# Finer product ordering in the FFN output stage, a gpsimd-queue load for the weight sums, and reuse of FFN operand buffers in the final normalisation

A Trainium2 kernel in Tile, reviewed for correctness before it was run.

## The reference

~~~python
import jax, jax.numpy as jnp
from jax import lax
import numpy as np
D_MODEL = 1024
BATCH = 1
SEQ = 512
DEPTH = 2
DEC_BATCH = 8
DEC_SEQ = 16
PAST_LEN = 512
CHUNK = 64
LEFT_CHUNKS = 8
BAND_LEFT = LEFT_CHUNKS * CHUNK
BAND = BAND_LEFT + CHUNK
N_HEADS = 16
HEAD_DIM = D_MODEL // N_HEADS
CONV_WIDTH = 31
CONV_HIST = CONV_WIDTH - 1
FFN_HIDDEN = -(-8 * D_MODEL // (3 * 256)) * 256
REL_CLIP = 128
N_REL = 2 * REL_CLIP + 1
N_A_LAYERS = DEPTH // 2
N_B_LAYERS = DEPTH - N_A_LAYERS
EPS = 1e-6
NEG_INF = -1e30
kernel_name = "yoco_conformer_chunk_band_attention_stream_step"
def rms_norm(x, g):
    xf = x.astype(jnp.float32)
    y = xf * lax.rsqrt(jnp.mean(xf * xf, axis=-1, keepdims=True) + EPS)
    return (y * g.astype(jnp.float32)).astype(x.dtype)
def layer_norm(x, g, b):
    xf = x.astype(jnp.float32)
    mu = jnp.mean(xf, axis=-1, keepdims=True)
    var = jnp.mean(jnp.square(xf - mu), axis=-1, keepdims=True)
    y = (xf - mu) * lax.rsqrt(var + EPS)
    return (y * g.astype(jnp.float32) + b.astype(jnp.float32)).astype(x.dtype)
def swiglu_ffn(h, g, w_in, w_out):
    a, b = jnp.split(rms_norm(h, g) @ w_in, 2, axis=-1)
    return h + (jax.nn.silu(a) * b) @ w_out
def conv_module(h, hist, g, w_pw1, b_pw1, w_dw, b_dw, ln_g, ln_b, w_pw2, b_pw2):
    a, gate = jnp.split(rms_norm(h, g) @ w_pw1 + b_pw1, 2, axis=-1)
    glu = a * jax.nn.sigmoid(gate)
    full = jnp.concatenate([hist.astype(glu.dtype), glu], axis=1)
    y = lax.conv_general_dilated(
        full, w_dw[:, None, :].astype(full.dtype), window_strides=(1,), padding="VALID",
        dimension_numbers=("NWC", "WIO", "NWC"), feature_group_count=D_MODEL) + b_dw
    y = jax.nn.silu(layer_norm(y, ln_g, ln_b))
    return h + y @ w_pw2 + b_pw2, full[:, -CONV_HIST:]
def rel_bias_band(table, n_q, n_k, left):
    dist = jnp.arange(n_q)[:, None] + left - jnp.arange(n_k)[None, :]
    idx = jnp.clip(dist, -REL_CLIP, REL_CLIP) + REL_CLIP
    return table[:, idx].astype(jnp.float32)
def band_attention_prompt(q, k, v, table):
    B, T, H, Dh = q.shape
    nc = T // CHUNK
    scale = HEAD_DIM ** -0.5
    pad = ((0, 0), (BAND_LEFT, 0), (0, 0), (0, 0))
    kp = jnp.pad(k, pad)
    vp = jnp.pad(v, pad)
    bias = rel_bias_band(table, CHUNK, BAND, BAND_LEFT)
    q_chunks = q.reshape(B, nc, CHUNK, H, Dh).transpose(1, 0, 2, 3, 4)
    def one_chunk(args):
        c, q_blk = args
        start = c * CHUNK
        k_blk = lax.dynamic_slice_in_dim(kp, start, BAND, axis=1)
        v_blk = lax.dynamic_slice_in_dim(vp, start, BAND, axis=1)
        s = jnp.einsum("bqhd,bkhd->bhqk", q_blk, k_blk).astype(jnp.float32) * scale + bias
        valid = (start - BAND_LEFT + jnp.arange(BAND)) >= 0
        s = jnp.where(valid[None, None, None, :], s, NEG_INF)
        p = jax.nn.softmax(s, axis=-1).astype(v_blk.dtype)
        return jnp.einsum("bhqk,bkhd->bqhd", p, v_blk)
    out = lax.map(one_chunk, (jnp.arange(nc), q_chunks))
    return out.transpose(1, 0, 2, 3, 4).reshape(B, T, H * Dh)
def band_attention_sample(q, k_all, v_all, table):
    B, S, H, Dh = q.shape
    W = k_all.shape[1] - S
    scale = HEAD_DIM ** -0.5
    bias = rel_bias_band(table, S, W + S, W)
    s = jnp.einsum("bqhd,bkhd->bhqk", q, k_all).astype(jnp.float32) * scale + bias
    p = jax.nn.softmax(s, axis=-1).astype(v_all.dtype)
    return jnp.einsum("bhqk,bkhd->bqhd", p, v_all).reshape(B, S, H * Dh)
def run_trunk(x, conv_hist, past_k, past_v,
              norm_conv, w_pw1, b_pw1, w_dw, b_dw, ln_g, ln_b, w_pw2, b_pw2,
              norm_kv, w_kv, norm_attn, w_q, w_o, rel_bias,
              norm_ffn, w_ffn_in, w_ffn_out, norm_final):
    B, T, _ = x.shape
    h = x
    new_hist = []
    k = v = None
    for l in range(DEPTH):
        if l < N_A_LAYERS:
            h, st = conv_module(h, conv_hist[l], norm_conv[l], w_pw1[l], b_pw1[l], w_dw[l],
                                b_dw[l], ln_g[l], ln_b[l], w_pw2[l], b_pw2[l])
            new_hist.append(st)
        else:
            if l == N_A_LAYERS:
                k, v = jnp.split(rms_norm(h, norm_kv) @ w_kv, 2, axis=-1)
                k = k.reshape(B, T, N_HEADS, HEAD_DIM)
                v = v.reshape(B, T, N_HEADS, HEAD_DIM)
            j = l - N_A_LAYERS
            q = (rms_norm(h, norm_attn[j]) @ w_q[j]).reshape(B, T, N_HEADS, HEAD_DIM)
            if past_k is None:
                o = band_attention_prompt(q, k, v, rel_bias[j])
            else:
                o = band_attention_sample(q, jnp.concatenate([past_k.astype(k.dtype), k], axis=1),
                                          jnp.concatenate([past_v.astype(v.dtype), v], axis=1),
                                          rel_bias[j])
            h = h + o @ w_o[j]
        h = swiglu_ffn(h, norm_ffn[l], w_ffn_in[l], w_ffn_out[l])
    return rms_norm(h, norm_final), jnp.stack(new_hist, axis=0), k, v
def setup_inputs(seed: int = 0) -> dict:
    key = jax.random.key(seed)
    ks = jax.random.split(key, 32)
    D, F, HD = D_MODEL, FFN_HIDDEN, N_HEADS * HEAD_DIM
    cache_rows = min(BAND_LEFT, PAST_LEN)
    def nrm(k, shape, scale):
        return jax.random.normal(k, shape, jnp.float32) * scale
    return {
        "x_prompt": nrm(ks[0], (BATCH, SEQ, D), 1.0),
        "x_sample": nrm(ks[1], (DEC_BATCH, DEC_SEQ, D), 1.0),
        "cache_conv": nrm(ks[2], (N_A_LAYERS, DEC_BATCH, CONV_HIST, D), 0.5),
        "cache_k": nrm(ks[3], (DEC_BATCH, cache_rows, N_HEADS, HEAD_DIM), 1.0),
        "cache_v": nrm(ks[4], (DEC_BATCH, cache_rows, N_HEADS, HEAD_DIM), 1.0),
        "norm_conv": 1.0 + nrm(ks[5], (N_A_LAYERS, D), 0.01),
        "w_pw1": nrm(ks[6], (N_A_LAYERS, D, 2 * D), D ** -0.5),
        "b_pw1": nrm(ks[7], (N_A_LAYERS, 2 * D), 0.01),
        "w_dw": nrm(ks[8], (N_A_LAYERS, CONV_WIDTH, D), CONV_WIDTH ** -0.5),
        "b_dw": nrm(ks[9], (N_A_LAYERS, D), 0.01),
        "ln_g": 1.0 + nrm(ks[10], (N_A_LAYERS, D), 0.01),
        "ln_b": nrm(ks[11], (N_A_LAYERS, D), 0.01),
        "w_pw2": nrm(ks[12], (N_A_LAYERS, D, D), D ** -0.5),
        "b_pw2": nrm(ks[13], (N_A_LAYERS, D), 0.01),
        "norm_kv": 1.0 + nrm(ks[14], (D,), 0.01),
        "w_kv": nrm(ks[15], (D, 2 * HD), D ** -0.5),
        "norm_attn": 1.0 + nrm(ks[16], (N_B_LAYERS, D), 0.01),
        "w_q": nrm(ks[17], (N_B_LAYERS, D, HD), D ** -0.5),
        "w_o": nrm(ks[18], (N_B_LAYERS, HD, D), HD ** -0.5),
        "rel_bias": nrm(ks[19], (N_B_LAYERS, N_HEADS, N_REL), 0.2),
        "norm_ffn": 1.0 + nrm(ks[20], (DEPTH, D), 0.01),
        "w_ffn_in": nrm(ks[21], (DEPTH, D, 2 * F), D ** -0.5),
        "w_ffn_out": nrm(ks[22], (DEPTH, F, D), F ** -0.5),
        "norm_final": 1.0 + nrm(ks[23], (D,), 0.01),
    }
def reference(x_prompt, x_sample, cache_conv, cache_k, cache_v,
              norm_conv, w_pw1, b_pw1, w_dw, b_dw, ln_g, ln_b, w_pw2, b_pw2,
              norm_kv, w_kv, norm_attn, w_q, w_o, rel_bias,
              norm_ffn, w_ffn_in, w_ffn_out, norm_final):
    weights = (norm_conv, w_pw1, b_pw1, w_dw, b_dw, ln_g, ln_b, w_pw2, b_pw2,
               norm_kv, w_kv, norm_attn, w_q, w_o, rel_bias,
               norm_ffn, w_ffn_in, w_ffn_out, norm_final)
    B, T, _ = x_prompt.shape
    zero_hist = jnp.zeros((N_A_LAYERS, B, CONV_HIST, D_MODEL), x_prompt.dtype)
    y_prompt, conv_prompt, k_full, v_full = run_trunk(x_prompt, zero_hist, None, None, *weights)
    keep = min(BAND_LEFT, T)
    k_prompt = k_full[:, T - keep:]
    v_prompt = v_full[:, T - keep:]
    y_sample, conv_sample, k_sample, v_sample = run_trunk(x_sample, cache_conv, cache_k, cache_v, *weights)
    return (y_prompt, y_sample, conv_prompt, conv_sample, k_prompt, v_prompt, k_sample, v_sample)
_drawn_inputs = setup_inputs
def setup_inputs(seed=0):
    import zlib
    import numpy as np
    out = dict(_drawn_inputs(seed))
    spreads = {}
    factors = {'norm_conv': 5.064,
     'b_pw1': 5.259,
     'b_dw': 3.99,
     'ln_g': 7.641,
     'ln_b': 7.876,
     'b_pw2': 4.632,
     'norm_kv': 23.48,
     'norm_attn': 33.34,
     'rel_bias': 10.666,
     'norm_ffn': 6.19,
     'norm_final': 33.823,
     'cache_k': 4.098,
     'cache_v': 8.0}
    for name, (base, spread) in spreads.items():
        noise = np.random.default_rng([zlib.crc32(name.encode()), seed]).standard_normal(out[name].shape)
        drawn = base * np.exp(spread * noise) if base else spread * noise
        out[name] = __import__('jax').numpy.asarray(drawn.astype(out[name].dtype))
    for name, factor in factors.items():
        out[name] = (out[name] * factor).astype(out[name].dtype)
    return out
~~~

## The kernel before

This version passed the check below.

Parts that the change does not touch are left out, as marked.

~~~python
from contextlib import ExitStack
import concourse.bass as bass
import concourse.tile as tile
from concourse import mybir
from concourse._compat import with_exitstack
from concourse.masks import make_identity
F32 = mybir.dt.float32
F32R = mybir.dt.float32r
I32 = mybir.dt.int32
AF = mybir.ActivationFunctionType
ALU = mybir.AluOpType
PSUM = bass.MemoryType.PSUM
P = 128
D = 1024
KT = D // P
F = 2816
FT = F // P
H = 16
NP = H // 2
DH = 64
T = 512
NB = 8
SB = 16
W = 31
HIST = W - 1
SEG = HIST + SB
NSC = NB * SEG
NPC = HIST + T + 2
RELW = 384
NT = T + NB * SB
EPS = 1e-6
NEG = -1e30
GR = ((0, 256), (256, 384))
GS = ((0, 320), (320, 320))
FP = (8, 4)
HP = 2000
CUT, LCUT, SQCUT = 8, (5, 5), (1, 8)
PO = {2: 0, 4: 1}
# ... lines 39 to 41 left out
SQ = 'aaaaaaaa'
C01 = 4
NB1 = 2
CVT = 4
HA = T + NB * SB - 320 - NB * SB
NXA, NXB = NB * SEG + HIST + HA, HIST + 320
SSQ = 'avavavav'
SCUT = 8
CB, QB, KB = 8, 1, 1
NSTD = 3
NH = NT // 2
X11, X21, XT2, XT1, XT3, XT4, X22 = range(7)
NCH, CW = 3, 6
HIX = {X11: 0, X21: 1, XT1: 2, XT2: 3, XT3: 4, X22: 5, XT4: 6}
QORD = "50 a0 10 a1 20 51 11 60 30 21 70 61 31 40 52 71 12 22 41 62 32 53 72 13 23 42 63 33"
BO = "a0 s0 a1 s1 b0 b1 t0 p0 c0 t1 c1"
BL = "a0 s0 o2 a1 o2 s1 o2 t0 o2 b0 b1 o2 c0 t1 o2 c1 o2 p0 o2"
SSQ1 = 'ppapappp'
LNO = ((0, 1, 4, 5, 6, 2, 3, 7), (0, 1, 4, 2, 3, 5, 6, 7))
PLAN = ("a0 y x1 b0 b1 q0 dp1s0 c2 ds1p2 D3 C4 S3 q3 ds2 C5 E6 S4 A4 F6 B4 E7 S5 A5 F7 S6 A6 S7 "
        "A7 n0 B5 L7 B6 B7 s0 n1 w0 w1")
V_NCONV, V_BPW1, V_BDW, V_LNG, V_LNB, V_BPW2 = 0, 8, 24, 32, 40, 48
V_NKV, V_NATT, V_NFFN, V_NFIN, V_N = 56, 64, 72, 88, 96
V_DW, V_DW4, V_NDW = 0, KT * W, KT * W + KT * 32
@with_exitstack
def tile_trunk(ctx, tc, xT, vecs, hist, w_pw1, w_pw2, w_in0, w_out0, w_os0, w_in1, w_out1, w_os1,
               w_kq, w_v, w_o, rel, kc, vc, y_out, convp_out, convs_out, k_out, v_out):
    nc = tc.nc
    cst = ctx.enter_context(tc.tile_pool(name="cst", bufs=1))
    wp = ctx.enter_context(tc.tile_pool(name="wp", bufs=2))
    early = tps = ExitStack()
    xp = early.enter_context(tc.tile_pool(name="xp", bufs=1))
    w2 = early.enter_context(tc.tile_pool(name="w2", bufs=2, space=PSUM))
    uid = [0]
    gr = list(GS)
    tw = [320]
    sqt = ["sq", "acc", 1]
    mm = tps.enter_context(tc.tile_pool(name="mm0", bufs=4, space=PSUM))
    tp = tps.enter_context(tc.tile_pool(name="tp0", bufs=2))
# ... lines 81 to 83 left out
    def mmt(n=512):
        return mm.tile([P, n], F32, tag="mm", name=nm("mm"))
    def w2t():
        return w2.tile([P, 1024], F32, tag="w2", name=nm("w2"))
    h = cst.tile([P, KT, NT], F32, name="h", tag="h")
    def load_x(g):
        g0, n = gr[g]
        for k in range(0, KT, 4):
            nc.sync.dma_start(h[:, k:k + 4, g0:g0 + n], xT[g][:, k:k + 4, :])
    load_x(0)
    vec = cst.tile([P, V_N], F32, name="vec", tag="vec")
    nc.scalar.dma_start(vec, vecs[:, 0:V_N])
    ident = cst.tile([P, P], F32, name="ident", tag="ident")
    make_identity(nc, ident)
    mhalf = cst.tile([P, 4], F32, name="mhalf", tag="mhalf")
    nc.gpsimd.memset(mhalf, -0.5)
    onec = cst.tile([P, 1], F32, name="onec", tag="onec")
    nc.gpsimd.memset(onec, 1.0 / D)
    hb1 = cst.tile([P, 2 * KT], F32, name="hb1", tag="hb1")
# ... lines 103 to 106 left out
    def wsplit(src, k, n, parts=1, pool=0, cuts=1, gains=None):
        raw = wp.tile([P, 2048], F32, tag="raw", name=nm("raw"))
        hi = wp.tile([P, 2048], F32R, tag="whi", name=nm("whi"))
        lo = wp.tile([P, 2048], F32R, tag="wlo", name=nm("wlo"))
# ... lines 111 to 138 left out
    def new_xs(g):
        n = gr[g][1]
        return (xp.tile([P, KT, n], F32R, tag=f"xh{g}", name=nm("xh")),
                xp.tile([P, KT, n], F32R, tag=f"xl{g}", name=nm("xl")))
    def mm3(ps, wts, xs):
        last = len(wts) - 1
        for i, ((wh, wl), (xh, xl)) in enumerate(zip(wts, xs)):
# ... lines 146 to 148 left out
    def square(s, n, eng="a", q=None):
        if q is None:
            q = tp.tile([P, tw[0]], F32, tag=sqt[0], name=nm("sq"))
# ... lines 152 to 159 left out
    def colmean(st, pieces, n, cut, tag, eng=nc.gpsimd, accp=None):
# ... lines 161 to 163 left out
        for s in pieces[:cut]:
# ... lines 165 to 167 left out
            if acc is None:
                acc = accp or tp.tile([P, tw[0]], F32, tag=sqt[1], name=nm("acc"), bufs=sqt[2])
            eng.tensor_tensor(out=acc[:, :n], in0=prev, in1=s(), op=ALU.add)
            prev = acc[:, :n]
        if prev is not None:
            srcs.append(lambda: prev)
        srcs += pieces[cut:]
        w = len(srcs)
        for k, f in enumerate(srcs):
            s = f()
            for t, a in enumerate(tiles(n)):
                nc.tensor.matmul(st[:, 512 + t * w + k:513 + t * w + k], s[:, a:a + P],
                                 onec, start=True, stop=True)
        r = tp.tile([P, 4], F32, tag=tag, name=nm(tag))
        if w > 1:
            nc.vector.tensor_reduce(out=r[:, :nt],
                                    in_=st[:, 512:512 + nt * w].rearrange("p (t k) -> p t k", k=w),
                                    op=ALU.add, axis=mybir.AxisListType.X)
            return r, r[:, :nt]
        return r, st[:, 512:512 + nt]
    def spread(st, r, n):
        for t, a in enumerate(tiles(n)):
            nc.tensor.matmul(st[:, a:a + P], r[:, t:t + 1].to_broadcast([P, P]), ident,
                             start=True, stop=True)
        return st[:, :n]
    def rsqrt(y, v):
        u = tp.tile([P, 4], F32, tag="rsu", name=nm("rsu"))[:, :y.shape[-1]]
# ... lines 195 to 200 left out
            nc.vector.scalar_tensor_tensor(out=y, in0=u, scalar=1.5, in1=y, op0=ALU.add,
                                           op1=ALU.mult)
    def rstd_bc(pieces, n, engs=SQ, cut=CUT, r2=None, eng=nc.gpsimd, newton=False,
                accp=None, sqs=None):
        st = w2t()
        nt = len(tiles(n))
        r, v = colmean(st, [lambda s=s, e=e, i=i: square(s, n, e, sqs if sqs is None else sqs[:, i, :])
                         for i, (s, e) in enumerate(zip(pieces, engs))], n,
                       cut, "rst", eng, accp)
        nc.vector.tensor_scalar(out=r[:, :nt], in0=v, scalar1=EPS, scalar2=None,
                                op0=ALU.add)
        if r2 is None:
            r2 = tp.tile([P, 4], F32, tag="rst2", name=nm("rst2"))
        if newton:
            rsqrt(r2[:, :nt], r[:, :nt])
        else:
            nc.gpsimd.tensor_tensor(out=r2[:, :nt], in0=r[:, :nt], in1=mhalf[:, :nt], op=ALU.pow)
        return spread(st, r2, n), r2
    def hp(g, k):
        g0, n = gr[g]
        return h[:, k, g0:g0 + n]
    def rms(g, gain, engs=SQ, cut=CUT, eng=nc.gpsimd, hold=None):
        n = gr[g][1]
        bc, _ = rstd_bc([hp(g, k) for k in range(KT)], n, engs, cut, None, eng,
                        accp=hold and hold())
        xh, xl = new_xs(g)
        for k in range(KT):
            t = hold() if hold and k < 2 else tp.tile([P, tw[0]], F32, tag="n1", name=nm("n1"),
                                                       bufs=NB1)
            nc.vector.scalar_tensor_tensor(out=t[:, :n], in0=hp(g, k), scalar=col(gain, k),
                                           in1=bc, op0=ALU.mult, op1=ALU.mult)
            xsplit(t[:, :n], xh[:, k, :], xl[:, k, :])
        return xh, xl, None, None
    def rms_late(g, gain, engs=SQ, cut=CUT):
        n = gr[g][1]
        xh, xl = new_xs(g)
        for k in range(KT):
            src = hp(g, k)
            if gain is not None:
                t = tp.tile([P, tw[0]], F32, tag="n1", name=nm("n1"), bufs=NB1)
                nc.vector.tensor_scalar(out=t[:, :n], in0=src, scalar1=col(gain, k),
                                        scalar2=None, op0=ALU.mult)
                src = t[:, :n]
            xsplit(src, xh[:, k, :], xl[:, k, :])
        rt = cst.tile([P, 4], F32, tag=f"rt{g}", name=nm("rt"))
        with tc.high_priority(offset=HP):
            bc, _ = rstd_bc([hp(g, k) for k in range(KT)], n, engs, cut, rt,
                            nc.vector if g else nc.gpsimd)
        b = xp.tile([P, n], F32, tag=f"bc{g}", name=nm("bc"))
        nc.scalar.activation(out=b, in_=bc, func=AF.Copy)
        return xh, xl, b, rt
    def xk(x, ks):
        return [(x[0][:, k, :], x[1][:, k, :]) for k in ks]
    def ffn(l, w_in, w_out, w_os, tail, hf):
        nonlocal w2, mm, tp
        def fpool(name, bufs, **kw):
            return hf.enter_context(tc.tile_pool(name=f"{name}{l}", bufs=bufs, reuse_waits="tile",
                                                 **kw))
        xo = fpool("xo", 1)
        XH, XL = [None] * 7, [None] * 7
        def new_x(i):
            for t, v in ("H", XH), ("L", XL):
                v[i] = xo.tile([P, 4, NH], F32R, name=nm(f"X{t}{i}"), tag=f"X{t}{i}")
# ... lines 264 to 270 left out
        hpf = hs.enter_context(tc.tile_pool(name="hpf", bufs=1, reuse_waits="tile"))
# ... lines 272 to 274 left out
        def two(i, dt=F32R):
            return hpf.tile([P, 2, NH], dt, tag=f"d{i}", name=nm("hid"))
        def one(i, dt=F32R):
            return hpf.tile([P, NH], dt, tag=f"o{i}", name=nm("hid"))
# ... lines 279 to 284 left out
        def wraw():
            return wp.tile([P, 2048], F32, tag="raw", name=nm("raw"))
        wbig = [[wp.tile([P, 2048], F32R, tag="w" + t, name=nm("w" + t)) for t in ("hi", "lo")]
                for _ in range(2)]
        slots = [(wx.tile([P, 512], F32R, tag=f"shi{i}", name=nm("shi"), bufs=1),
                  wx.tile([P, 512], F32R, tag=f"slo{i}", name=nm("slo"), bufs=1), 0)
# ... lines 291 to 293 left out
        def slot():
            turn[0] += 1
            hi, lo, o = slots[(turn[0] - 1) % len(slots)]
            return (hi, lo), o
        def w_std(src, small):
            raw = wraw()
            if small:
                ws = [slot() for _ in range(3)]
                ws.append(([two(i).rearrange("p a n -> p (a n)") for i in (12, 13)], 0))
            else:
                ws = [slot() for _ in range(4)]
            for i in range(0, 2048, 1024):
                nc.sync.dma_start(raw[:, i:i + 1024], src[:, i:i + 1024])
                with tc.high_priority(offset=HP):
                    n = 512 if small else 1024
                    for j in range(i, i + 1024, n):
                        cut(*ws[j // 512], raw[:, j:j + n])
            return ws[1], ws[0], ws[2], ws[3]
        def w_seven(src, out=False):
            n = src.shape[-1] // 4
            raw, ws = wraw(), {}
            s1 = wx.tile([P, 512], F32, tag="s1", name=nm("s1"))[:, :n]
            nc.sync.dma_start(s1, src[:, 2 * n:3 * n])
            nc.sync.dma_start(raw[:, :4 * n], src)
            a12, a11, a21, a22 = (raw[:, n * i:n * i + n] for i in range(4))
            with tc.high_priority(offset=HP):
                nc.gpsimd.dma_start(s1, src[:, 3 * n:4 * n], accum_op=add)
                for x in ((XT1, X11, X21, XT2, X22, XT3, XT4) if out else
                          (X11, X21, XT2, XT1, XT3, XT4, X22)):
                    if x == XT2:
                        nc.vector.tensor_tensor(out=a21, in0=a11, in1=a21, op=add)
                        nc.vector.tensor_tensor(out=a11, in0=s1, in1=a11, op=add)
                    elif x == X22:
                        nc.vector.tensor_tensor(out=a12, in0=a12, in1=a11, op=add)
                    ws[x] = slot()
                    cut(*ws[x], {XT1: s1, X11: a11, X21: a12, XT2: a11, X22: a12, XT3: a21,
                                 XT4: a22}[x])
            return ws
        def product(pt, w, xs, first, o=0):
            (hi, lo), o0 = w
            for k, (xh, xl) in enumerate(xs):
                c = slice(o0 + k * P, o0 + k * P + P)
                for i, (wt, v) in enumerate(((hi[:, c], xh), (lo[:, c], xh), (hi[:, c], xl))):
                    nc.tensor.matmul(pt, wt, v, start=(first and k == i == 0),
                                     stop=(k == len(xs) - 1 and i == 2), skip_group_check=True)
        def xproduct(pt, w, x, first):
            product(pt, w, [(XH[x][:, k, :], XL[x][:, k, :]) for k in range(4)], first)
        def keep(tag, pt):
            t = tp.tile([P, NH], F32, tag=tag, name=nm(tag))
            with tc.high_priority(offset=HP):
                nc.scalar.activation(out=t, in_=pt, func=AF.Copy)
            return t
        def plus(t, pt):
            with tc.high_priority(offset=HP):
                nc.vector.tensor_tensor(out=t, in0=pt, in1=t, op=add)
        def silu(t, src):
            with tc.high_priority(offset=HP):
                nc.scalar.activation(out=t, in_=src, func=AF.Silu)
        def std(ws, half, sink):
            pa, pb = mmt()[:, :NH], mmt()[:, :NH]
            for k, x in enumerate(((X11, X21), (XT4, X22))[half]):
                xproduct(pa, ws[k], x, k == 0)
                xproduct(pb, ws[2 + k], x, k == 0)
            t = tp.tile([P, NH], F32, tag="t1", name=nm("t1"))
            silu(t, pa)
            sink(half, t, pb)
        def gate(out, a, b, neg):
# ... lines 361 to 366 left out
        def plain(hid):
            def sink(half, a, b):
                with tc.high_priority(offset=HP):
                    gate(a, a, b, True)
                    put(*[x[:, half, :] for x in hid], a)
            return sink
        def combined(HH, HL, kp, second, held, neg, early=None):
            def own(c, src):
                for H_, j in ((HH, 2 * HIX[c]), (HL, 2 * HIX[c] + 1)):
                    if kp == 0:
                        t = two(j)
# ... lines 378 to 381 left out
            def sink(half, a, b):
                if early is not None and half == 0:
                    t = early
                else:
                    tag = f"B{half}{int(second)}"
                    t = tp.tile([P, NH], F32, tag=tag, name=nm(tag), bufs=1)
                with tc.high_priority(offset=HP):
                    gate(t, a, b, neg)
                    if half == 0:
# ... lines 391 to 396 left out
                    else:
                        t1, b21, b12 = held
                        minus(t1, t1, t)
                        own(XT2, t1)
                        own(X22, t)
                        nc.vector.tensor_tensor(out=b12, in0=t, in1=b12, op=sub)
                        own(XT3, b12)
                        minus(b21, t1, b21)
                        own(XT4, b21)
            return sink
        def seven(src, sink, before):
            ws = w_seven(src)
            pa, pb = mmt()[:, :NH], mmt()[:, :NH]
            xproduct(pa, ws[X11], X11, True)
            t1 = keep("t1", pa)
            before(0)
            xproduct(pb, ws[X21], X21, True)
            plus(t1, pb)
            silu(t1, t1)
            before(1)
            xproduct(pa, ws[XT2], XT2, False)
            t2 = keep("t2", pa)
            pe = mmt()[:, :NH]
            xproduct(pe, ws[XT1], XT1, True)
            xproduct(pa, ws[XT3], XT3, False)
            t3 = keep("t3", pa)
            plus(t3, pe)
            def after(i):
                if i == 0:
                    xproduct(pa, ws[XT4], XT4, False)
                    sink(0, t1, pa)
                else:
                    xproduct(pe, ws[X22], X22, False)
                    plus(t2, pe)
                    silu(t2, t2)
                    sink(1, t2, t3)
            return after
        def out_chunk(c, HH, HL, after):
            ws, pts = {}, {}
            prod = {5: ("e", XT1, True, 1, 1), 1: ("a", X11, True, 0, 0),
                    2: ("b", X21, True, 0, 0), 6: ("a", XT2, False, 1, 0),
                    3: ("e", X22, False, 1, 0), 7: ("a", XT3, False, 1, 1),
                    4: ("a", XT4, False, 0, 1)}
            def go(i, u):
                if u not in ws:
                    o = (4 * c + u) * 12 * P
                    ws[u] = w_seven(w_os[:, o:o + 12 * P], True)
                b, x, first, half, row = prod[i]
                if first:
                    pts[b, u] = mmt()[:, :NH]
                pt = pts[b, u]
                product(pt, ws[u][x], list(zip(HH[x], HL[x])), first)
                hv = h[:, 2 * u + row, half * NH:half * NH + NH]
                with tc.high_priority(offset=HP):
                    nc.vector.tensor_tensor(out=hv, in0=hv, in1=pt, op=sub if row else add)
            for t in QORD.split():
                if t[0] == "a":
                    after(int(t[1]))
                else:
                    go(int(t[0]), int(t[1]))
            return lambda i: go((7, 4)[i], 3)
        def stats(half):
            bc, _ = rstd_bc([h[:, k, half * NH:half * NH + NH] for k in range(KT)], NH, SQ, 6, None,
                            (nc.gpsimd, nc.vector)[half], half == 1)
            nc.scalar.activation(out=bcw[half], in_=bc, func=AF.Copy)
        def xnorm(t, half, k0):
            for k in range(4):
                nc.vector.scalar_tensor_tensor(out=t[k],
                                               in0=h[:, k0 + k, half * NH:half * NH + NH],
                                               scalar=col(V_NFFN + l * KT, k0 + k),
                                               in1=bcw[half], op0=mult, op1=mult)
        def xput(x, t):
            for k in range(4):
                put(XH[x][:, k, :], XL[x][:, k, :], t[k])
        def xsub(out, a, b, neg=False):
            for k in range(4):
                if neg:
# ... lines 474 to 480 left out
        b11 = one(6, F32)
        with tc.high_priority(offset=HP):
            stats(0)
            xnorm(x11, 0, 0)
# ... lines 485 to 487 left out
        HH, HL = {}, {}
        helds = [[None] * 3, [None] * 3]
        sinks = [combined(HH, HL, jj // 2, jj % 2, helds[jj // 2], False,
                          b11 if jj == 2 else None)
                 for jj in range(NSTD)]
# ... lines 493 to 514 left out
        with tc.high_priority(offset=HP):
            xput(XT4, x21)
        def idle(i):
            pass
        after = idle
        for c in range(NCH):
            for jj in range(NSTD if c == 0 else 0, CW):
                if jj % 2 == 0:
                    held = [None] * 3
                if jj == NSTD and c == 0:
                    held = helds[1]
                after = seven(w_in[CW * c + jj], combined(HH, HL, jj // 2, jj % 2, held, True),
                              after)
            after = out_chunk(c, HH, HL, after)
            HH, HL = {}, {}
        hids = [(two(2 * jj), two(2 * jj + 1)) for jj in range(FT - NCH * CW)]
        for jj, hid in enumerate(hids):
            after = seven(w_in[NCH * CW + jj], plain(hid), after)
        after(0)
        after(1)
        done = []
        for m0 in (0, 4):
            raw, w = wraw(), wbig[m0 // 4]
            nc.sync.dma_start(raw.rearrange("p (m c) -> p m c", m=4),
                              w_out[m0:m0 + 4].rearrange("m p c -> p m c"))
            with tc.high_priority(offset=HP):
                for o in range(0, 2048, 1024):
                    cut(w, o, raw[:, o:o + 1024])
            done += [(m0 + i, [(w[0][:, b:b + P], w[1][:, b:b + P])
                               for b in range(512 * i, 512 * i + 512, P)]) for i in range(4)]
        for g0, n in tail:
            for m, w in done:
                pt = mmt()
                mm3(pt[:, :n], w, [[x.rearrange("p a n -> p (a n)")[:, g0:g0 + n] for x in t]
                                   for t in hids])
                with tc.high_priority(offset=HP):
                    nc.vector.tensor_tensor(out=h[:, m, g0:g0 + n], in0=pt[:, :n],
                                            in1=h[:, m, g0:g0 + n], op=add)
        hs.close()
    cv = early
    cp = cv.enter_context(tc.tile_pool(name="cp", bufs=1))
    dr = cv.enter_context(tc.tile_pool(name="dr", bufs=2, space=bass.MemoryType.DRAM))
    dwv = cp.tile([P, V_NDW], F32, name="dwv", tag="dwv")
    def load_hist(c0, c1):
        nc.sync.dma_start(gs[:, c0:c1], hist[:, c0:c1])
    def dcol(i):
        return dwv[:, i:i + 1]
    gall = cp.tile([P, KT, NSC + NPC], F32, name="gall", tag="gall")
    gs = gall[:, :, 0:NSC].rearrange("p k (s w) -> p k s w", w=SEG)
    gp = gall[:, :, NSC:]
    nc.gpsimd.memset(gp[:, :, 0:HIST], 0.0)
    nc.gpsimd.memset(gp[:, :, HIST + T:], 0.0)
    i4 = cst.tile([P, 32], F32, name="i4", tag="i4")
    nc.gpsimd.tensor_tensor(out=i4, in0=ident[:, 0:32], in1=ident[:, 32:64], op=ALU.add)
    for b in range(2, 4):
        nc.gpsimd.tensor_tensor(out=i4, in0=i4, in1=ident[:, 32 * b:32 * b + 32], op=ALU.add)
    y = [cp.tile([P, KT, NH], F32, name=f"y{g}", tag=f"y{g}") for g in range(2)]
    w00 = wsplit(w_pw1[0], 16, P, cuts=4, pool=PL1[0])
    with tc.high_priority(offset=2 * HP):
        xs = [rms(0, V_NCONV, SSQ, SCUT, nc.vector), None]
    load_hist(0, 2)
    w01 = wsplit(w_pw1[1], 16, P, cuts=C01, pool=PL1[1])
    nc.scalar.dma_start(dwv, vecs[:, V_N:])
    def w4t():
        return cp.tile([P, 1024], F32, tag="w4", name=nm("w4"), bufs=3)
    def glu(c, g, wh, wl, mid=None):
        glu_(c, g, wh, wl, mid)
        if g == 0:
            nc.sync.dma_start(convs_out[:, c], gs[:, c])
    def glu_(c, g, wh, wl, mid):
        n = gr[g][1]
        ps = []
        for ab in range(2):
            pt = mmt()
            mm3(pt[:, :n], [(wh[:, (ab * 8 + k) * P:(ab * 8 + k + 1) * P],
                             wl[:, (ab * 8 + k) * P:(ab * 8 + k + 1) * P]) for k in range(KT)],
                xk(xs[g], range(KT)))
            ps.append(pt[:, :n])
            if mid and ab == 0:
                mid()
        with tc.high_priority(offset=HP):
            t = tp.tile([P, tw[0]], F32, tag="t1", name=nm("t1"))
            nc.scalar.activation(out=t[:, :n], in_=ps[1], func=AF.Tanh, scale=0.5,
                                 bias=hb1[:, KT + c:KT + c + 1])
            a = tp.tile([P, tw[0]], F32, tag="t2", name=nm("t2"))
# ... lines 600 to 611 left out
    def to_y(c, o, n, src, **kw):
        for g in range(2):
            u, v = max(o, g * NH), min(o + n, g * NH + NH)
            if u < v:
                nc.scalar.activation(out=y[g][:, c, u - g * NH:v - g * NH], in_=src[:, u - o:v - o],
                                     **kw)
    def taps(c, part, j):
        if part:
            return gp[:, c, j:j + T]
# ... lines 621 to 638 left out
    def conv_pool(c):
        acc = cp.tile([P, T], F32, tag="ca", name=nm("ca"))
        for j in range(W):
            wj = dcol(V_DW + c * W + j)
            pr = acc if j == 0 else cp.tile([P, T], F32, tag="cvt", name=nm("cvt"), bufs=CVT)
# ... lines 644 to 655 left out
    def conv_shift(c, tag, c0, n, late=False):
        nt = NXA if tag == "a" else NXB
        sc = dr.tile([P, nt], F32, tag="s" + tag, name=nm("s" + tag), bufs=3)[:, 0:n]
        nc.sync.dma_start(sc, gall[:, c, c0:c0 + n])
        return (lambda: conv_read(sc, tag, n, nt)) if late else conv_read(sc, tag, n, nt)
    def conv_read(sc, tag, n, nt):
        x4 = cp.tile([P, 4, nt], F32, tag="x" + tag, name=nm("x" + tag), bufs=2)
        for s in range(4):
            nc.sync.dma_start(x4[32 * s:32 * s + 32, :, 0:n - s],
                              sc[:, s:n].rearrange("(q p) w -> p q w", q=4))
        return x4
    def conv_pe(c, part):
        w4, xa, xb = x4s[c]
        pt = mmt()
        n = {"S": NB * SB, "A": HA, "B": NH}[part]
        for tg in range(8):
            r = 96 if tg == 7 else P
            for q in range(4):
                if part == "S":
                    mv = xa[0:r, q, 0:NSC].rearrange("p (s w) -> p s w", w=SEG)
                    mv = mv[:, :, 4 * tg:4 * tg + SB]
                elif part == "A":
                    mv = xa[0:r, q, NSC + 4 * tg:NSC + 4 * tg + n]
                else:
                    mv = xb[0:r, q, 4 * tg:4 * tg + n]
                nc.tensor.matmul(pt[32 * q:32 * q + 32, 0:n], w4[0:r, 4 * tg + q, :], mv,
                                 start=(tg == 0), stop=(tg == 7))
        o = {"S": 0, "A": NB * SB, "B": NH}[part]
        to_y(c, o, n, pt, func=AF.Identity, bias=col(V_BDW, c))
    def conv_ln(g):
        n = gr[g][1]
        mu = w2t()
        order = LNO[g]
        r, v = colmean(mu, [lambda c=c: y[g][:, c, :] for c in order], n, LCUT[g], "mst")
        if v is not r:
            nc.vector.tensor_copy(r[:, :len(tiles(n))], v)
        spread(mu, r, n)
        for c in order:
            nc.vector.tensor_tensor(out=y[g][:, c, :], in0=y[g][:, c, :], in1=mu[:, :n],
                                    op=ALU.subtract)
        sq = xp.tile([P, KT, n], F32, tag="xl1", name=nm("sql"))
        bc, _ = rstd_bc([y[g][:, c, :] for c in order], n, SQ, SQCUT[g], sqs=sq)
        z = new_xs(g)
        with tc.high_priority(offset=HP * (1 - g)):
            for c in range(KT):
                yc = y[g][:, c, :]
                nc.vector.tensor_tensor(out=yc, in0=yc, in1=bc, op=ALU.mult)
                s = cp.tile([P, T], F32, tag="cvt", name=nm("cvt"), bufs=CVT)[:, :n]
                nc.scalar.activation(out=s, in_=yc, func=AF.Silu, scale=col(V_LNG, c),
# ... lines 705 to 707 left out
    def pw2(g, z):
        n = gr[g][1]
        for m2 in M2[g]:
# ... lines 711 to 715 left out
            for i in range(2):
                m = 2 * m2 + i
                pt = mmt()
                mm3(pt[:, :n], [(wh[:, (i * 8 + k) * P:(i * 8 + k + 1) * P],
                                 wl[:, (i * 8 + k) * P:(i * 8 + k + 1) * P]) for k in range(KT)],
                    xk(z, range(KT)))
                nc.vector.scalar_tensor_tensor(out=hp(g, m), in0=pt[:, :n], scalar=col(V_BPW2, m),
                                               in1=hp(g, m), op0=ALU.add, op1=ALU.add)
    zs, pws, x4s = {}, {0: w00, 1: w01}, {}
    def step(op, arg):
        c = int(arg[-1]) if arg else 0
        if op == "a":
            glu(c, 0, *pws[c])
        elif op == "b":
            glu(c, 1, *pws[c])
        elif op == "c":
            w = pws.get(c) or wsplit(w_pw1[c], 16, P, pool=PL1[c])
            pws[c + 1] = wsplit(w_pw1[c + 1], 16, P)
            load_hist(c, c + 1)
# ... lines 735 to 781 left out
    op_ = early.enter_context(tc.tile_pool(name="op", bufs=1, reuse_waits="tile"))
    xp = early.enter_context(tc.tile_pool(name="xp1", bufs=1, reuse_waits="tile"))
    w2 = early.enter_context(tc.tile_pool(name="w2c", bufs=2, space=PSUM, reuse_waits="tile"))
    mm = tps.enter_context(tc.tile_pool(name="mm3", bufs=4, space=PSUM, reuse_waits="tile"))
    tp = tps.enter_context(tc.tile_pool(name="tp2", bufs=2, reuse_waits="tile"))
# ... lines 787 to 789 left out
    am = at.enter_context(tc.tile_pool(name="am", bufs=2, space=PSUM))
    mm = at.enter_context(tc.tile_pool(name="mm1", bufs=2, space=PSUM))
    def amt():
        return am.tile([P, 512], F32, tag="am", name=nm("am"))
    sp = at.enter_context(tc.tile_pool(name="sp", bufs=2))
    ap = at.enter_context(tc.tile_pool(name="ap", bufs=1))
    qbd = []
    for i in range(2):
        q = ap.tile([P, NB, 2, SB], F32, name=f"qbd{i}", tag=f"qbd{i}")
        nc.gpsimd.memset(q, 0.0)
        qbd.append(q)
    t256 = cst.tile([P, H], F32, name="t256", tag="t256")
    L = P * RELW
    nc.sync.dma_start(t256, bass.AP(tensor=rel.tensor, offset=rel.offset, ap=[[0, P], [L, H]]))
    BP = ap.tile([P, 2, 512], F32, name="BP", tag="BP")
    nc.gpsimd.memset(BP[:, :, 0:256], 0.0)
    BS = ap.tile([P, 576], F32, name="BS", tag="BS")
    nc.gpsimd.memset(BS[:, 0:384], 0.0)
    nc.gpsimd.memset(BS[:, 512:576], NEG)
    ts_ = cst.tile([P, NP], F32, name="t256s", tag="t256s")
# ... lines 810 to 815 left out
    def bias_load(p):
# ... lines 817 to 825 left out
        bt = ap.tile([P, 160], F32, tag="bt", name=nm("bt"), bufs=1)
# ... lines 827 to 840 left out
    GKQ = [((2 * k + t) * P, (2 * k + t + 1) * P, col(base, k))
           for t, base in enumerate((V_NKV, V_NATT)) for k in range(KT)]
    GV = [(k * 256, (k + 1) * 256, col(V_NKV, k)) for k in range(KT)]
    SOFF = {3: 0, 2: 512, 0: 896, 1: 1024}
    POFF = (0, 512, 1024, 896)
    def softmax_rows(S, mx, sm, tiles):
        k = len(tiles)
        nb = ap.tile([P, 4], F32, tag="nb", name=nm("nb"), bufs=3)
# ... lines 849 to 853 left out
        rs = ap.tile([P, 4], F32, tag="rs", name=nm("rs"), bufs=3)
# ... lines 855 to 861 left out
    def proj_kq(p):
        wh, wl = wsplit(w_kq[p], 16, P, gains=GKQ)
        kt = op_.tile([P, NT], F32, tag="kt", name=nm("kt"), bufs=2)
        qt = op_.tile([P, NT], F32, tag="qt", name=nm("qt"), bufs=QB)
# ... lines 866 to 882 left out
    def proj_v(r):
        wh, wl = wsplit(w_v[r], 8, 256, gains=GV)
        VT = ap.tile([P, 5, 256], F32, tag="vt", name=nm("vt"), bufs=2)
# ... lines 886 to 914 left out
    ORD = (3, 2, 0, 1)
    def head_a(p, hh):
        kt, qt = kts[p], qts[p]
        r = slice(hh * DH, hh * DH + DH)
        S = sp.tile([P, 1280], F32, tag="S", name=nm("S"))
        mx = ap.tile([P, 4], F32, tag="mx", name=nm("mx"), bufs=3)
        sm = ap.tile([P, 4], F32, tag="sm", name=nm("sm"), bufs=3)
# ... lines 922 to 924 left out
        KK = ap.tile([P, 512], F32R, tag="KK", name=nm("KK"), bufs=KB)
        KL = ap.tile([P, 512], F32R, tag="KL", name=nm("KL"), bufs=KB)
        QQ = ap.tile([P, 512], F32R, tag="QQ", name=nm("QQ"), bufs=KB)
# ... lines 928 to 955 left out
    def head_b(S):
        PT = sp.tile([P, 1280], F32, tag="PT", name=nm("PT"))
# ... lines 958 to 972 left out
    def pair_c(p, PTs):
        VT = vts[p // 2]
# ... lines 975 to 984 left out
    def samp_a(p, u, st):
        qb, kt = qbd[p % 2], kts[p]
        cache = []
        for src in (kc[p, u], vc[p, u].rearrange("p b k d -> p b (k d)")):
            for i in range(2):
                t = ap.tile([P, 2, 512], F32, tag="cache", name=nm("cache"), bufs=CB)
                nc.sync.dma_start(t, src[:, 2 * i:2 * i + 2, :])
                cache.append(t)
        KC, VC = cache[:2], cache[2:]
# ... lines 994 to 1000 left out
        S = ap.tile([P, 576], F32, tag="Ss", name=nm("Ss"), bufs=2)
        mx = ap.tile([P, 4], F32, tag="mx", name=nm("mx"), bufs=3)
        sm = ap.tile([P, 4], F32, tag="sm", name=nm("sm"), bufs=3)
# ... lines 1004 to 1006 left out
    def samp_b(u, S):
# ... lines 1008 to 1013 left out
        PT = ap.tile([P, 640], F32, tag="PTs", name=nm("PTs"), bufs=1)
# ... lines 1015 to 1017 left out
    def samp_c(p, u, PT, rs, VC):
        v0 = 64 * u
        VT = vts[p // 2]
# ... lines 1021 to 1032 left out
        os_ = ap.tile([P, P], F32, tag="os", name=nm("os"), bufs=1)
# ... lines 1034 to 1057 left out
    for p in range(NP):
        bias_load(p)
        if p < NP - 1:
            oT[p] = (op_.tile([P, NT], F32R, tag="ohi", name=nm("ohi"), bufs=3),
                     op_.tile([P, NT], F32R, tag="olo", name=nm("olo"), bufs=3))
        else:
            oT[p] = (op_.tile([P, NT], F32, tag="kt", name=nm("ohi"), bufs=2).bitcast(F32R),
                     op_.tile([P, NT], F32, tag="qt", name=nm("olo"), bufs=QB).bitcast(F32R))
        ha, sa, pt, ps = {}, {}, {}, {}
        for op in (BL if p == NP - 1 else BO).split():
            i = int(op[1])
            if op[0] == "a":
                ha[i] = head_a(p, i)
# ... lines 1071 to 1078 left out
            elif op[0] == "o":
                if fill is None:
                    fill = halves(i)
                with tc.issue_after(step_end[0]):
                    next(fill)
            else:
                pair_c(p, (pt[0], pt[1]))
        if p + 1 < NP:
            run(proj_kq(p + 1))
        if p % 2 == 1 and p + 1 < NP:
            run(proj_v(p // 2 + 1))
        if p in PO:
            proj_o(PO[p])
    next(fill, None)
    for _ in halves(3):
        pass
    at.close()
    early.close()
    hf = ExitStack()
    ffn(1, w_in1, w_out1, w_os1, ((256, 384), (0, 256)), hf)
    tw[0] = 384
    sqt[:] = "sq", "acc", 1
    tp = hf.enter_context(tc.tile_pool(name="tp3", bufs=2, reuse_waits="tile"))
    bcs = {}
    with tc.high_priority(offset=HP):
        for g in (1, 0):
            bcs[g], _ = rstd_bc([hp(g, k) for k in range(KT)], GR[g][1], SQ, KT, None, nc.vector)
            if g == 1:
                b1 = tp.tile([P, 384], F32, tag="n1", name="b1", bufs=1)
                nc.scalar.activation(out=b1, in_=bcs[1], func=AF.Copy)
    for g in (1, 0):
        g0, n = GR[g]
        for k in range(KT):
            if k < FP[g]:
                nc.vector.scalar_tensor_tensor(out=hp(g, k), in0=hp(g, k), scalar=col(V_NFIN, k),
                                               in1=bcs[g], op0=ALU.mult, op1=ALU.mult)
            else:
                nc.scalar.activation(out=hp(g, k), in_=hp(g, k), func=AF.Copy,
                                     scale=col(V_NFIN, k))
                nc.gpsimd.tensor_tensor(out=hp(g, k), in0=hp(g, k), in1=b1, op=ALU.mult)
            if k % 2:
                nc.sync.dma_start(y_out[:, k - 1:k + 1, g0:g0 + n], h[:, k - 1:k + 1, g0:g0 + n])
    hf.close()
def kernel(**inputs):
    import numpy as np
    import concourse.bacc as bacc
    from concourse.bass_utils import run_bass_kernel_spmd
    a = {k: np.asarray(v) for k, v in inputs.items()}
    def feat(x):
        return x.T.reshape(KT, P, -1).transpose(1, 0, 2)
    def mtiles(w, k):
        return w.reshape(k, P, -1, P).transpose(2, 1, 0, 3)
    xs = feat(a["x_sample"].reshape(NB * SB, D))
    xp = feat(a["x_prompt"].reshape(T, D))
    xT = np.concatenate([xs, xp], axis=2)
    def vcol(v):
        return v.reshape(-1, P).T
# ... lines 1136 to 1176 left out
    ai = {k: nc.dram_tensor("in_" + k, v.shape, mybir.dt.from_np(v.dtype),
                            kind="ExternalInput").ap() for k, v in ins.items()}
    ao = {k: nc.dram_tensor("out_" + k, s, F32, kind="ExternalOutput").ap()
# ... lines 1180 to 1202 left out
~~~

## The change

The change keeps TensorE busy where an FFN output chunk begins. It splits some seven-product steps into a part over hidden blocks 0 and 1 and a part over block 2, so that ready work can run before the last hidden block is finished. `tc.issue_after` pins the PE order to the order written in `QORD`. The first load of the `s1` weight sum moves to the gpsimd queue, ahead of its accumulating DMA, and the final RMS norm takes its squares, accumulator and broadcast copy from the finished `XH` buffers instead of a new pool.

~~~diff
--- before.py
+++ after.py
@@ -1,5 +1,5 @@
-from contextlib import ExitStack
+from contextlib import ExitStack, nullcontext
 import concourse.bass as bass
 import concourse.tile as tile
 from concourse import mybir
 from concourse._compat import with_exitstack
@@ -52,9 +52,10 @@
 NH = NT // 2
 X11, X21, XT2, XT1, XT3, XT4, X22 = range(7)
 NCH, CW = 3, 6
 HIX = {X11: 0, X21: 1, XT1: 2, XT2: 3, XT3: 4, X22: 5, XT4: 6}
-QORD = "50 a0 10 a1 20 51 11 60 30 21 70 61 31 40 52 71 12 22 41 62 32 53 72 13 23 42 63 33"
+QORD = """50' 10' a0 50" 10" a1 20 60' 30' 51' 11' 60" 30" 51" 11" 70 21 61 40 31 52 71 12 22 41 62
+          32 53 72 13 23 42 63 33"""
 BO = "a0 s0 a1 s1 b0 b1 t0 p0 c0 t1 c1"
 BL = "a0 s0 o2 a1 o2 s1 o2 t0 o2 b0 b1 o2 c0 t1 o2 c1 o2 p0 o2"
 SSQ1 = 'ppapappp'
 LNO = ((0, 1, 4, 5, 6, 2, 3, 7), (0, 1, 4, 2, 3, 5, 6, 7))
@@ -203,9 +204,9 @@
     def rstd_bc(pieces, n, engs=SQ, cut=CUT, r2=None, eng=nc.gpsimd, newton=False,
                 accp=None, sqs=None):
         st = w2t()
         nt = len(tiles(n))
-        r, v = colmean(st, [lambda s=s, e=e, i=i: square(s, n, e, sqs if sqs is None else sqs[:, i, :])
+        r, v = colmean(st, [lambda s=s, e=e, i=i: square(s, n, e, sqs and sqs[i])
                          for i, (s, e) in enumerate(zip(pieces, engs))], n,
                        cut, "rst", eng, accp)
         nc.vector.tensor_scalar(out=r[:, :nt], in0=v, scalar1=EPS, scalar2=None,
                                 op0=ALU.add)
@@ -312,12 +313,12 @@
         def w_seven(src, out=False):
             n = src.shape[-1] // 4
             raw, ws = wraw(), {}
             s1 = wx.tile([P, 512], F32, tag="s1", name=nm("s1"))[:, :n]
-            nc.sync.dma_start(s1, src[:, 2 * n:3 * n])
             nc.sync.dma_start(raw[:, :4 * n], src)
             a12, a11, a21, a22 = (raw[:, n * i:n * i + n] for i in range(4))
             with tc.high_priority(offset=HP):
+                nc.gpsimd.dma_start(s1, src[:, 2 * n:3 * n])
                 nc.gpsimd.dma_start(s1, src[:, 3 * n:4 * n], accum_op=add)
                 for x in ((XT1, X11, X21, XT2, X22, XT3, XT4) if out else
                           (X11, X21, XT2, XT1, XT3, XT4, X22)):
                     if x == XT2:
@@ -328,17 +329,20 @@
                     ws[x] = slot()
                     cut(*ws[x], {XT1: s1, X11: a11, X21: a12, XT2: a11, X22: a12, XT3: a21,
                                  XT4: a22}[x])
             return ws
-        def product(pt, w, xs, first, o=0):
+        def product(pt, w, xs, first, ks=None):
             (hi, lo), o0 = w
-            for k, (xh, xl) in enumerate(xs):
+            n = len(xs)
+            for k in ks or range(n):
+                xh, xl = xs[k]
                 c = slice(o0 + k * P, o0 + k * P + P)
                 for i, (wt, v) in enumerate(((hi[:, c], xh), (lo[:, c], xh), (hi[:, c], xl))):
-                    nc.tensor.matmul(pt, wt, v, start=(first and k == i == 0),
-                                     stop=(k == len(xs) - 1 and i == 2), skip_group_check=True)
+                    last = nc.tensor.matmul(pt, wt, v, start=(first and k == i == 0),
+                                            stop=(k == n - 1 and i == 2), skip_group_check=True)
+            return last
         def xproduct(pt, w, x, first):
-            product(pt, w, [(XH[x][:, k, :], XL[x][:, k, :]) for k in range(4)], first)
+            return product(pt, w, [(XH[x][:, k, :], XL[x][:, k, :]) for k in range(4)], first)
         def keep(tag, pt):
             t = tp.tile([P, NH], F32, tag=tag, name=nm(tag))
             with tc.high_priority(offset=HP):
                 nc.scalar.activation(out=t, in_=pt, func=AF.Copy)
@@ -422,40 +426,48 @@
             t3 = keep("t3", pa)
             plus(t3, pe)
             def after(i):
                 if i == 0:
-                    xproduct(pa, ws[XT4], XT4, False)
+                    last = xproduct(pa, ws[XT4], XT4, False)
                     sink(0, t1, pa)
                 else:
-                    xproduct(pe, ws[X22], X22, False)
+                    last = xproduct(pe, ws[X22], X22, False)
                     plus(t2, pe)
                     silu(t2, t2)
                     sink(1, t2, t3)
+                return last
             return after
         def out_chunk(c, HH, HL, after):
             ws, pts = {}, {}
             prod = {5: ("e", XT1, True, 1, 1), 1: ("a", X11, True, 0, 0),
                     2: ("b", X21, True, 0, 0), 6: ("a", XT2, False, 1, 0),
                     3: ("e", X22, False, 1, 0), 7: ("a", XT3, False, 1, 1),
                     4: ("a", XT4, False, 0, 1)}
-            def go(i, u):
+            def go(i, u, part):
                 if u not in ws:
                     o = (4 * c + u) * 12 * P
                     ws[u] = w_seven(w_os[:, o:o + 12 * P], True)
                 b, x, first, half, row = prod[i]
                 if first:
                     pts[b, u] = mmt()[:, :NH]
                 pt = pts[b, u]
-                product(pt, ws[u][x], list(zip(HH[x], HL[x])), first)
+                with tc.issue_after(last[0]) if last else nullcontext():
+                    ins = product(pt, ws[u][x], list(zip(HH[x], HL[x])), first,
+                                  {"": None, "'": (0, 1), '"': (2,)}[part])
+                last[:] = [ins.ins]
+                if part == "'":
+                    return
                 hv = h[:, 2 * u + row, half * NH:half * NH + NH]
                 with tc.high_priority(offset=HP):
                     nc.vector.tensor_tensor(out=hv, in0=hv, in1=pt, op=sub if row else add)
+            last = []
             for t in QORD.split():
                 if t[0] == "a":
-                    after(int(t[1]))
+                    with tc.issue_after(last[0]):
+                        last[:] = [after(int(t[1])).ins]
                 else:
-                    go(int(t[0]), int(t[1]))
-            return lambda i: go((7, 4)[i], 3)
+                    go(int(t[0]), int(t[1]), t[2:])
+            return lambda i: go((7, 4)[i], 3, "")
         def stats(half):
             bc, _ = rstd_bc([h[:, k, half * NH:half * NH + NH] for k in range(KT)], NH, SQ, 6, None,
                             (nc.gpsimd, nc.vector)[half], half == 1)
             nc.scalar.activation(out=bcw[half], in_=bc, func=AF.Copy)
@@ -550,8 +562,12 @@
                 with tc.high_priority(offset=HP):
                     nc.vector.tensor_tensor(out=h[:, m, g0:g0 + n], in0=pt[:, :n],
                                             in1=h[:, m, g0:g0 + n], op=add)
         hs.close()
+        def spare(i):
+            t = xo.tile([P, 4, NH], F32, name=nm("spare"), tag=f"XH{i}")
+            return t.rearrange("p a n -> p (a n)")
+        return spare
     cv = early
     cp = cv.enter_context(tc.tile_pool(name="cp", bufs=1))
     dr = cv.enter_context(tc.tile_pool(name="dr", bufs=2, space=bass.MemoryType.DRAM))
     dwv = cp.tile([P, V_NDW], F32, name="dwv", tag="dwv")
@@ -693,9 +709,10 @@
         for c in order:
             nc.vector.tensor_tensor(out=y[g][:, c, :], in0=y[g][:, c, :], in1=mu[:, :n],
                                     op=ALU.subtract)
         sq = xp.tile([P, KT, n], F32, tag="xl1", name=nm("sql"))
-        bc, _ = rstd_bc([y[g][:, c, :] for c in order], n, SQ, SQCUT[g], sqs=sq)
+        bc, _ = rstd_bc([y[g][:, c, :] for c in order], n, SQ, SQCUT[g],
+                        sqs=[sq[:, i, :] for i in range(KT)])
         z = new_xs(g)
         with tc.high_priority(offset=HP * (1 - g)):
             for c in range(KT):
                 yc = y[g][:, c, :]
@@ -1094,18 +1111,19 @@
         pass
     at.close()
     early.close()
     hf = ExitStack()
-    ffn(1, w_in1, w_out1, w_os1, ((256, 384), (0, 256)), hf)
-    tw[0] = 384
-    sqt[:] = "sq", "acc", 1
-    tp = hf.enter_context(tc.tile_pool(name="tp3", bufs=2, reuse_waits="tile"))
+    spare = ffn(1, w_in1, w_out1, w_os1, ((256, 384), (0, 256)), hf)
     bcs = {}
     with tc.high_priority(offset=HP):
         for g in (1, 0):
-            bcs[g], _ = rstd_bc([hp(g, k) for k in range(KT)], GR[g][1], SQ, KT, None, nc.vector)
+            n, (t0, t1, t2, t3) = GR[g][1], ([spare(i) for i in range(4)] if g else
+                                             [spare(i) for i in (4, 5, 6)] + [None])
+            sqs = [t[:, n * i:n * i + n] for t in (t0, t1, t2) for i in range(3)]
+            bcs[g], _ = rstd_bc([hp(g, k) for k in range(KT)], n, SQ, KT, None, nc.vector,
+                                accp=sqs[8], sqs=sqs)
             if g == 1:
-                b1 = tp.tile([P, 384], F32, tag="n1", name="b1", bufs=1)
+                b1 = t3[:, 0:384]
                 nc.scalar.activation(out=b1, in_=bcs[1], func=AF.Copy)
     for g in (1, 0):
         g0, n = GR[g]
         for k in range(KT):
~~~

## The check

The check is the build for the chip, then a run in the instruction-level simulator with its race detector on. The run must end, and the outputs must be finite and agree with the reference within bounds. The ways it can end:

A. it passes
B. a data race: two accesses to the same memory (SBUF, PSUM or DRAM) that nothing orders, a PSUM bank conflict among them
C. a semaphore race: a wait that different increments can meet, or an increment or clear that is not ordered with a wait and can change what the wait sees
D. deadlock or hang: instructions wait on each other for ever, whether the build finds the cycle, the simulator stops, or the run times out
E. NaN or inf turns up in an output or on the way
F. wrong values: finite, but they differ from the reference by more than the check allows
G. a read of memory that was never written or still holds another tile's data, or an access out of bounds
H. the build refuses the kernel: no space, an operand or instruction that the hardware rules do not allow, or a check of the builder such as low-precision accumulation
I. the chip stops the program with an error

## The review, before the run

**Split products and their PSUM tiles (least trusted).** A chunk holds three hidden blocks: `12 * P` columns over four quadrants give n = 384 = 3·P. So `'` means k = 0, 1 and `"` means k = 2. `go` now runs twice for one product, but its allocation is unchanged: `if first: pts[b, u] = mmt()[:, :NH]`. `prod[5]` and `prod[1]` have `first` True, and that test ignores `part`.

Tracing `50' 10' a0 50" 10"`:
- `50'` makes tile A, writes k = 0 with start=True and then adds k = 1. It returns without evacuating.
- `10'` does the same with tile B.
- `50"` enters `if first` again and replaces `pts["e", 0]` with a new tile C. Its only k is 2, so `start=(first and k == i == 0)` is False for all three matmuls.
- `10"` does the same with D.

Nothing ever reads A or B through `pts` again. C and D get no start matmul. The PSUM page of the Trainium skill says that a matmul without the first flag adds wherever the written bit is set. These banks were written by earlier FFN matmuls, so k = 2 is added to whatever the slot last held. `skip_group_check=True` silences the group check.

The fault recurs at `51"` and `11"`. That is four products per chunk, three chunks and two `ffn` calls: 24 bad bases. `60`, `30`, `70` and `40` then accumulate on the replaced tiles, so the error spreads over both rows and both halves of `h`.

One escape exists. A's accessors end at `50'`, so its slot is free early. If the allocator hands C exactly A's slot, and D exactly B's, the old partial is still there and the sum is right by luck. No line requires that: `mmt()` promises any free slot of tag `mm`. The simulator may also count the accumulate as a read of an earlier tile's bytes, which would be G.

**`60'`/`60"` and `30'`/`30"`.** These have `first` False, so both parts use the same tile. Safe.

**PSUM slots.** Live at `10'`: pa, pe, e0, a0 = 4. `a0` lets pa go, and b0 goes after its add. Abandoned tiles release early. No slot cycle found.

**Weight ring.** At `51'`, `w_seven` takes seven slots while XT2, X22, XT3 and XT4 of u = 0 are still needed. The old order had the same four pending at `51`. At `52`, two of u = 1 remain, as before.

**`issue_after`.** The edges follow code order on PE only. `after` and `product` both return the last matmul, and the `after` passed to `out_chunk` always comes from `seven`. `last` is filled before the first `a0`. Safe.

**`s1`.** A plain gpsimd DMA is followed by an accumulating gpsimd DMA to the same bytes. Sharing a queue does not order them; the completion wait that Tile derives from the tile dependency must. Small race risk.

**`sqs`.** `sqs and sqs[i]` handles None and lists, and the `conv_ln` caller now passes a list of eight views. Safe.

**`spare`.** Each tile is 4·320 = 1280 columns. Three pieces of 384 need 1152, and three of 256 need 768. Nine views cover eight squares plus `sqs[8]` as the accumulator. `b1` sits in its own tile `t3`. Tags XH0–3 and XH4–6 are disjoint, and `xo` lives in `hf`, which is still open. `tw` staying at its old value does not matter, because neither `sq` nor `acc` is allocated here. The small `rst` tiles now come from the FFN's `tp`, whose definition is not shown but must outlive `hs`.

**Numerics.** Losing two of three contraction blocks in many products, or adding stale partials, is far beyond rounding. The stale data is finite, so wrong values are likelier than NaN.

Chances: A 0.11, B 0.05, C 0.01, D 0.05, E 0.06, F 0.45, G 0.23, H 0.03, I 0.01.

Forecast: F.

## The result

The version read memory that it had not written, or went out of bounds.

~~~text
RuntimeError: Attempt to read data for psum tensor mm_448_3814 (id: 96) accessed memory that's potentially conflicting with
  - mm_430_3650 (line 86, id: 92)
~~~

## The repair

A later version passed the same check. Against the failing version:

~~~diff
--- before.py
+++ after.py
@@ -47,20 +47,20 @@
 NXA, NXB = NB * SEG + HIST + HA, HIST + 320
 SSQ = 'avavavav'
 SCUT = 8
 CB, QB, KB = 8, 1, 1
 NSTD = 3
 NH = NT // 2
 X11, X21, XT2, XT1, XT3, XT4, X22 = range(7)
 NCH, CW = 3, 6
 HIX = {X11: 0, X21: 1, XT1: 2, XT2: 3, XT3: 4, X22: 5, XT4: 6}
-QORD = """50' 10' a0 50" 10" a1 20 60' 30' 51' 11' 60" 30" 51" 11" 70 21 61 40 31 52 71 12 22 41 62
-          32 53 72 13 23 42 63 33"""
+QORD = """50' a0 a1 10' 50" 10" 20 60' 30' 51' 60" 30" 51" 70 11 21 40 61 31 52 71 12 22 41 62 32 53 72
+          13 23 42 63 33"""
 BO = "a0 s0 a1 s1 b0 b1 t0 p0 c0 t1 c1"
 BL = "a0 s0 o2 a1 o2 s1 o2 t0 o2 b0 b1 o2 c0 t1 o2 c1 o2 p0 o2"
 SSQ1 = 'ppapappp'
 LNO = ((0, 1, 4, 5, 6, 2, 3, 7), (0, 1, 4, 2, 3, 5, 6, 7))
 PLAN = ("a0 y x1 b0 b1 q0 dp1s0 c2 ds1p2 D3 C4 S3 q3 ds2 C5 E6 S4 A4 F6 B4 E7 S5 A5 F7 S6 A6 S7 "
         "A7 n0 B5 L7 B6 B7 s0 n1 w0 w1")
 V_NCONV, V_BPW1, V_BDW, V_LNG, V_LNB, V_BPW2 = 0, 8, 24, 32, 40, 48
 V_NKV, V_NATT, V_NFFN, V_NFIN, V_N = 56, 64, 72, 88, 96
 V_DW, V_DW4, V_NDW = 0, KT * W, KT * W + KT * 32
@@ -441,19 +441,19 @@
             prod = {5: ("e", XT1, True, 1, 1), 1: ("a", X11, True, 0, 0),
                     2: ("b", X21, True, 0, 0), 6: ("a", XT2, False, 1, 0),
                     3: ("e", X22, False, 1, 0), 7: ("a", XT3, False, 1, 1),
                     4: ("a", XT4, False, 0, 1)}
             def go(i, u, part):
                 if u not in ws:
                     o = (4 * c + u) * 12 * P
                     ws[u] = w_seven(w_os[:, o:o + 12 * P], True)
                 b, x, first, half, row = prod[i]
-                if first:
+                if first and part != '"':
                     pts[b, u] = mmt()[:, :NH]
                 pt = pts[b, u]
                 with tc.issue_after(last[0]) if last else nullcontext():
                     ins = product(pt, ws[u][x], list(zip(HH[x], HL[x])), first,
                                   {"": None, "'": (0, 1), '"': (2,)}[part])
                 last[:] = [ins.ins]
                 if part == "'":
                     return
                 hv = h[:, 2 * u + row, half * NH:half * NH + NH]
~~~

## Which parts matter

Each of these was run through the same check:

- only the part of the repair at lines 56 to 57 (from `QORD = """50' 10' a0 50" 10" a1 20 60' 30' 51' 11' 60" 30" 51" 11" 70 `) of the failing version: read memory that it had not written, or went out of bounds, as before
- only the part of the repair at lines 450 to 450 (from `if first:`) of the failing version: passed the check

## Why

**Fault.** `go` now runs twice for a split product, once with `'` (k = 0 and 1) and once with `"` (k = 2). Its allocation did not follow: `if first:` guards `pts[b, u] = mmt()[:, :NH]`, and `first` comes from `prod[i]`, so it is the same in both halves. `prod[5]` and `prod[1]` have `first` True.

**Order of events, for `50'` then `50"`.**
1. `50'` makes a tile, writes it with start=True at k = i = 0, adds the rest of k = 0 and all of k = 1, and returns at `if part == "'":` without evacuating.
2. `50"` enters `if first:` again, makes a second tile and overwrites `pts["e", 0]`. The first tile now has no later user.
3. `product` runs only k = 2. `start=(first and k == i == 0)` is False for all three of its matmuls.

The new tile's first access is therefore an accumulating matmul, which needs the old contents wherever the written bit is set, in bytes this tile has never written. Its slot last belonged to another tile.

This fits the message: a read for `mm_448_3814` conflicts with `mm_430_3650`. Counting the printed lines, line 86 of the failing version is the `return` of `mmt`, so the earlier owner is a tile of the same `mm` tag. `10'`/`10"`, `51'`/`51"` and `11'`/`11"` have the same defect. `60'`/`60"` and `30'`/`30"` do not, because their `first` is False and both halves use the tile already in `pts`.

`skip_group_check=True` is set on these matmuls. Whether the group check would otherwise have objected was not run.

**Repair.** `if first and part != '"':` makes the tile only for a whole product or a first half. The second half then adds k = 2 to the tile that holds k = 0 and 1, and the evacuation reads the full sum. This cures the fault: the split product has one tile, one start and one stop. Alone, this line passed the check.

The new `QORD` does not remove the fault. It still contains `50'`/`50"`, `10'`/`10"` and `51'`/`51"`, each of which would replace its tile, and alone it failed as before. The version with only line 450 repaired keeps the failing version's order and passes, so that order is not at fault.

The same passing run clears the other edits for this check: the `s1` load on the gpsimd queue, the `issue_after` edges, `spare`, the `sqs` lists and the dropped `tp3` pool.

**Not settled.** The message does not say which split product, chunk or `ffn` call it stopped at. It does not name the reading instruction; the accumulating matmul follows from the code. It also does not show whether `mm_430_3650` is the tile abandoned by the first half or some other `mm` tile.

## On a chip

It would very probably do harm on a chip: by the PSUM page of the Trainium skill, a matmul without the first flag adds to whatever is there where the written bit is set and raises no error, so the k = 2 part would be added to stale contents while the k = 0 and 1 parts stay behind in the abandoned tile. If the second tile landed on the first one's slot with nothing written between, the sum would come out right by luck. This rests on that page and the code; no chip run is shown.

## The review in hindsight

The review named the cause but chose F instead of G. It found `if first:` ignoring `part`, traced `50"` to a fresh tile without a start matmul, and correctly cleared `60` and `30`, whose `first` is False.

The step that went wrong is "These banks were written by earlier FFN matmuls, so k = 2 is added to whatever the slot last held." That is what the chip's PSUM does. It was carried over to the simulated run as if that run would go on to the comparison. The review then wrote that the simulator "may also count the accumulate as a read of an earlier tile's bytes" and left it at 0.23.

Its own trace already settled the order: the new tile's first access has start False on a bank that earlier matmuls had written, so it is a read before any write of that tile. With a checker that follows tile ownership, that stops the run before any output is compared.

The same reasoning closes the "One escape exists" paragraph for this check. Even in the first half's slot, the bytes would belong to the earlier tile, not to the one being read.

The points on `issue_after`, the slots, the weight ring, `spare` and `sqs` agree with the run in which line 450 alone was repaired.

## What to carry to other kernels

When one accumulation group is split over several calls, check that everything done once per group stays once: the tile allocation, the start flag, the stop flag and the evacuation. Here start and stop were tied to k and evacuation to the part, but allocation was still tied only to `first`. If nothing has been written to a new PSUM tile and its first matmul has start False, that matmul reads before any write wherever an earlier matmul left the written bit set; here the simulator stopped the run before any value was compared. By the PSUM page of the Trainium skill, a chip would raise no error and simply add to stale data where the written bit is set.
